# A change to a kernel

A Trainium2 kernel in raw Bass. Each change is traced through the code before it is run; then its result is given, and at the end why.

## The inputs

From the reference program:

~~~python
D_MODEL = 1024
BATCH = 1
SEQ = 256
DEPTH = 4
N_MIXERS = 3
N_A_LAYERS = (DEPTH + 2) // 3
N_B_LAYERS = (DEPTH + 1) // 3
N_C_LAYERS = DEPTH // 3
RMS_EPS = 1e-6
CONV_W = 3
NA_HEAD_DIM = 64
NA_HEADS = D_MODEL // NA_HEAD_DIM
GRID_W = 64
NA_MAX_ROWS = 8
NA_COLS = 16
NA_QCOLS = 16
NA_SPAN = NA_QCOLS + NA_COLS
HYENA_ORDER = 2
HYENA_BANDS = 16
HYENA_EMB = 1 + 2 * HYENA_BANDS
HYENA_FILTER_HIDDEN = 64
HYENA_DECAY_TARGET = 1e-2
HYENA_FAST_DECAY = 0.3
HYENA_SLOW_DECAY = 1.5
FFN_HIDDEN = ((8 * D_MODEL + 3 * 256 - 1) // (3 * 256)) * 256
DEPTH_2 = 1
N_META = 16
CHUNK = 128
META_PAD = (-N_META) % CHUNK
RET_HEADS = 8
RET_DK = 64
RET_DV = 128
RET_QK_W = RET_HEADS * RET_DK
RET_V_W = RET_HEADS * RET_DV
MLA_HEADS = 8
MLA_Q_RANK = 384
MLA_KV_RANK = 256
MLA_NOPE = 64
MLA_ROPE = 32
MLA_DV = 64
MLA_QK = MLA_NOPE + MLA_ROPE
D_FF = ((-(-8 * D_MODEL // 3) + 255) // 256) * 256
ROPE_BASE = 10000.0
GN_EPS = 1e-5
D_IN = int(sum(SPLIT_SIZES))
def setup_inputs(seed=0):
    out = dict(first_inputs(seed))
    for name, value in second_inputs(seed + 1).items():
        if name != "x":
            out[name + "_2"] = value
    return out
def setup_inputs(seed=0):
    import zlib
    import numpy as np
    out = dict(_drawn_inputs(seed))
    spreads = {}
    factors = {'b_q_norm_g': 8.0,
     'b_k_norm_g': 8.0,
     'b_rpb': 8.0,
     'c_short_b': 7.004,
     'c_f_b1': 8.0,
     'c_f_b2': 8.0,
     'c_f_freq': 8.0,
     'norm_mix_w_2': 8.0,
     'ret_gn_w_2': 8.0,
     'mla_q_norm_w_2': 8.0,
     'mla_kv_norm_w_2': 8.0,
     'norm_ffn_w_2': 7.53}
    for name, (base, spread) in spreads.items():
        noise = np.random.default_rng([zlib.crc32(name.encode()), seed]).standard_normal(out[name].shape)
        drawn = base * np.exp(spread * noise) if base else spread * noise
        out[name] = __import__('jax').numpy.asarray(drawn.astype(out[name].dtype))
    for name, factor in factors.items():
        out[name] = (out[name] * factor).astype(out[name].dtype)
    return out
~~~

## The kernel

This version passes the check below. Parts that the changes do not touch are left out, as marked.

~~~python
import math
from contextlib import ExitStack
import numpy as np
import concourse.bass as bass
from concourse import mybir
F32 = mybir.dt.float32
F32R = mybir.dt.float32r
ALU = mybir.AluOpType
ACT = mybir.ActivationFunctionType
AXX = mybir.AxisListType.X
P = 128
D = 1024
C = D // P
SEQ, META = 256, 16
L = SEQ + META
FF = 2816
FC = FF // P
DEPTH = 4
K8, K11 = 8, FC // 2
# ... lines 20 to 56 left out
class Phase:
    def __init__(self, name, panels, k, panel0, tile0, bank0, tiles, block0):
        self.name, self.n, self.k, self.p0, self.t0, self.b0 = name, panels, k, panel0, tile0, bank0
        self.tiles, self.block0 = tiles, block0
def plan():
    out, p, t, b, at = {}, 0, 0, 0, {K8: 0, K11: 0}
    seq = []
    for layer in range(DEPTH):
        seq += [(f"in{layer}", 24, K8, 24), (f"out{layer}", 8, K8, 8), (f"up{layer}", 2 * FC, K8, 2 * FC),
                (f"down{layer}", 16, K11, 8)]
    seq += [("in_ret", 24, K8, 24), ("in_mla", 6, K8, 6), ("in_gate", 16, K8, 16), ("ret_out", 8, K8, 8),
            ("mla_out", 4, K8, 8), ("w_o", 8, K8, 8), ("up4", 2 * FC, K8, 2 * FC), ("down4", 16, K11, 8)]
# ... lines 69 to 76 left out
PH, ORDER, PANELS = plan()
RTAB = {"center": 0, "rot": P, "cos": 2 * P, "sin": 2 * P + L}
NRTAB = 2 * P + 2 * L
RW = 512
ROFF = (2 * P, P, 0)
MTAB = {"rot": 0, "cos": P, "sin": P + L}
NMTAB = P + 2 * L
HC = 512
HJ = HC // P
YBASE = {"in0": 0, "in1": 8, "in2": 16, "in3": 24, "ret": 32, "mla": 40, "mrg": 44}
# ... lines 87 to 93 left out
class Chain:
    def __init__(self, eng, sem):
        self.eng, self.sem, self.n = eng, sem, 0
    def __call__(self, ins):
        self.n = self.n + 1
        ins.then_inc(self.sem, 1)
        self.eng.wait_ge(self.sem, self.n)
def build(nc, a, out):
    ctx = ExitStack()
    def sem(name):
        return ctx.enter_context(nc.semaphore(name))
    def sb(name, shape, dt=F32):
        return ctx.enter_context(nc.sbuf_tensor(name, shape, dt))
    def overlay(scope, parts):
        got = {}
        with ExitStack() as stage:
            for name, shape, dt in parts:
                got[name] = stage.enter_context(nc.sbuf_tensor(f"{scope}_{name}", shape, dt))
        return got
# ... lines 113 to 115 left out
    x = sb("x", [P, C, L])
    hyx = overlay("hyx", [("ab", [P, 2, 2, HC], F32), ("ut", [P, 2, HC], F32)])
    mlx = overlay("mlx", [("s", [P, 3, 2, L], F32), ("pt", [P, 2, 3, SEQ], F32)])
    xh = sb("xh", [P, C, L], F32R)
    xl = sb("xl", [P, C, L], F32R)
# ... lines 121 to 123 left out
    sumsq = sb("sumsq", [P, L])
    square = sb("square", [P, 2, L])
    root = sb("root", [P, L])
    rinv = sb("rinv", [P, L])
    mean_sq = sb("mean_sq", [P, L])
    newton = sb("newton", [P, L])
    gate = sb("gate", [P, 2, L])
    silu = sb("silu", [P, 2, L])
    up = sb("up", [P, 2, L])
    hid = sb("hid", [P, 2, L])
    filt_hid = sb("filt_hid", [P, SEQ])
    bank = [ctx.enter_context(nc.psum_tensor(f"bank{i}", [P, 512], F32)) for i in range(8)]
    start = overlay("start", [("conv", [P, 40 * 256], F32), ("filt_in", [EMB, SEQ + P], F32),
                              ("filt_w2", [FHID, P], F32), ("filt_x", [P, SEQ], F32)])
    filt_in, filt_w2, filt_x = start["filt_in"], start["filt_w2"], start["filt_x"]
    ffn = overlay("ffn", [("hh", [P, FC, L], F32R), ("hl", [P, FC, L], F32R)])
    Y = [("yh", [P, C, L], F32R), ("yl", [P, C, L], F32R)]
    cm = overlay("conv", Y + [("c", [P, C, SEQ], F32), ("cv", [P, C, SEQ], F32), ("cu", [P, 2, SEQ + 2], F32)])
    at = overlay("att", Y + [("qkv", [P, 24, SEQ], F32), ("sq", [P, 4, SEQ], F32), ("km", [NH, SEQ], F32),
                             ("kt", [NH, SEQ], F32), ("kr", [NH, SEQ], F32), ("qm", [P, 2 * NH], F32),
                             ("qt", [P, 2 * NH], F32), ("qr", [P, 2 * NH], F32), ("gain", [P, 1], F32),
# ... lines 145 to 152 stand in the diff
                    ("ge", [P, SEQ + RH * RW], F32), ("sd", [P, 2, 3, SEQ], F32)]
    rt = overlay("ret", rt_parts + [("vt", [P, 3, D], F32), ("tab", [P, NRTAB], F32)])
    rx = overlay("rel", rt_parts + [("rel", [P, 2, RW], F32), ("e2", [P, 2, RW], F32), ("lg", [P, 2, RH], F32),
                                    ("dec", [P, 2, RH], F32)])
    RETY = [("retyh", [P, C, L], F32R), ("retyl", [P, C, L], F32R)]
    ML0 = RETY + [("yh", [P, 4, L], F32R), ("yl", [P, 4, L], F32R)]
    gate_rows = rt["ge"][:, 0:16 * SEQ].rearrange("p (j n) -> p j n", j=16)
    latents = rt["t"][:, 8:14, :]
    keys_roped = rt["t"][:, 14:16, :]
    def decay_of(h):
        return rt["ge"][:, SEQ + RW * h:SEQ + RW * h + RW]
# ... lines 164 to 169 left out
    ml = overlay("mla", ML0 + [("c", [P, 6, L], F32), ("kr", [P, 2, L], F32),
                               ("q", [P, 2, SEQ], F32), ("pad", [P, 8 * L - 2 * SEQ], F32),
                               ("res", [P, C, SEQ], F32), ("qraw", [P, SEQ], F32), ("k", [P, 2, L], F32),
                               ("mx", [P, 3, 2], F32), ("sm", [P, 3, 2], F32), ("rs", [P, 3, 2], F32),
                               ("pad2", [P, RH * SEQ - SEQ - 2 * L - 18], F32), ("g", [P, 16, SEQ], F32),
# ... lines 175 to 177 left out
    def filter_parts(n):
        if n == 1:
            return [hy["frY"][:, 2 * p:2 * p + 2, :] for p in range(2)]
        return [hy["ab"][:, p] if n else hy["H"][:, 1, 2 * p:2 * p + 2, :] for p in range(2)]
    def magnitudes(n):
        return hy["H"][:, n % 2, 0:2, :]
# ... lines 184 to 189 left out
    pair = gate[:].rearrange("p a b -> p (a b)")[:, 0:HC]
    middle = square[:].rearrange("p a b -> p (a b)")[0:1, 0:HC]
    mg = overlay("mrg", ML0 + [("yh2", [P, C, L], F32R), ("yl2", [P, C, L], F32R), ("r", [P, C, SEQ], F32)])
# ... lines 193 to 197 left out
    A = slice(META, L)
    B = slice(0, L)
# ... lines 200 to 204 left out
    loaded = [sem(f"panel_loaded{i}") for i in range(RING)]
    start_loaded = sem("start_loaded")
    filt_loaded = sem("filt_loaded")
    panel_hi, panel_lo, panel_used = sem("panel_hi"), sem("panel_lo"), sem("panel_used")
    bank_free = sem("proj_bank_free")
    x_hi, x_lo = sem("x_hi"), sem("x_lo")
    norm_total, root_ready, rinv_ready = sem("norm_total"), sem("root_ready"), sem("rinv_ready")
    squared, sum_added = sem("squared"), sem("sum_added")
    gate_silu, hid_ready, hid_hi, hid_lo = sem("gate_silu"), sem("hid_ready"), sem("hid_hi"), sem("hid_lo")
    y_ready, y_hi, y_lo = sem("y_ready"), sem("y_hi"), sem("y_lo")
    dve_chain, act_chain, pool_chain = sem("dve_chain"), sem("act_chain"), sem("pool_chain")
    eps_set = sem("eps_set")
    filt_ps, filt_arg, filt_sin = sem("filt_ps"), sem("filt_arg"), sem("filt_sin")
# ... lines 218 to 224 stand in the diff
    ms = {s: sem(f"mla_{s}") for s in ("loaded", "tab", "uv", "squared", "sums", "ln", "mean", "rr", "normed", "krot", "kr", "vps", "vt",
                                       "qps", "qraw", "rot", "q", "kps", "k", "scores", "max", "exp", "p",
                                       "turned", "pt", "out")}
    gate_on = sem("gate_on")
    first_squares = sem("first_squares")
    conv_in, first_tap = sem("conv_in"), sem("first_tap")
    out_ready, stored = sem("out_ready"), sem("stored")
    SUMS = C + 1
    block = ctx.enter_context(nc.Block())
    ATT_V = [(PH["in1"].b0 + 16) % 4, (PH["in1"].b0 + 17) % 4]
# ... lines 235 to 250 left out
    def _(sp):
        sp.dma_start(x[:, :, A], a["xT"]).then_inc(start_loaded, 16)
        sp.dma_start(x[:, :, 0:META], a["metaT"]).then_inc(start_loaded, 16)
        sp.dma_start(vec[:], a["vec"]).then_inc(start_loaded, 16)
        sp.dma_start(con[:], a["con"]).then_inc(start_loaded, 16)
        sp.dma_start(filt_in[:], a["filt_in"]).then_inc(filt_loaded, 16)
        sp.dma_start(filt_w2[:], a["filt_w2"]).then_inc(filt_loaded, 16)
        def panels(ph, first, n):
            src, width = (a["w8"], K8 * P) if ph.k == K8 else (a["w11"], K11 * P)
            def one(i, j):
                p = ph.p0 + first + j + 4 * i
                slot = (ph.p0 + first + j) % RING
                if ph.p0 + first >= RING:
                    sp.wait_ge(panel_lo, p - RING + 1)
                sp.dma_start(raw[:, slot, 0:width], src[ph.block0 + first + j + 4 * i]).then_inc(loaded[slot], 16)
            if n >= 8:
                with sp.Fori(0, n // 4) as i:
                    for j in range(4):
                        one(i, j)
                for j in range(n % 4):
                    one(n // 4, j)
# ... lines 272 to 289 stand in the diff
                panels(ph, 0, 4)
                panels(ph, 4, 20)
            elif name == "up0":
                panels(ph, 0, 8)
                sp.dma_start(at["tab"][:], a["att_tab"]).then_inc(na["loaded"], 16)
                for q in range(4):
# ... lines 296 to 320 stand in the diff
                sp.dma_start(rx["rel"][:], a["ret_rel"]).then_inc(re["loaded"], 16)
                sp.dma_start(rx["dec"][:], a["decays"].broadcast_to([P, 2, RH])).then_inc(re["loaded"], 16)
                sp.dma_start(rt["tab"][:], a["ret_tab"]).then_inc(re["tab"], 16)
                panels(ph, 0, ph.n)
            elif name == "in_gate":
                panels(ph, 0, 4)
                sp.wait_ge(re["vps"], 8)
                sp.wait_ge(re["roped"], 8)
                sp.dma_start(ml["tab"][:], a["mla_tab"]).then_inc(ms["tab"], 16)
                panels(ph, 4, 4)
                panels(ph, 8, 3)
                sp.wait_ge(re["scores"], 2)
                for i in range(2):
                    sp.dma_start(uv[i], a["uv"][:, i, :]).then_inc(ms["uv"], 16)
                panels(ph, 11, 5)
                sp.wait_ge(re["yps"], RH)
                sp.wait_ge(re["sd"], RH)
                sp.dma_start(ml["uq"][:], a["uq"]).then_inc(ms["loaded"], 16)
                sp.dma_start(ml["uk"][:], a["uk"]).then_inc(ms["loaded"], 16)
            else:
                panels(ph, 0, ph.n)
        for m in range(C):
            sp.wait_ge(out_ready, m + 1)
            sp.dma_start(out[:, m, :], x[:, m, A]).then_inc(stored, 16)
        sp.wait_ge(stored, 16 * C)
    @block.tensor
    def _(pe):
        def panel(ph, i, j, hi, lo, cols, ready, place=None):
            slot = (ph.p0 + j) % RING
            pe.wait_ge(panel_lo, ph.p0 + j + 1 + 4 * i)
            if ph.name == "mla_out":
                groups = [(2 * j, range(4)), (2 * j + 1, range(4))]
            elif ph.k == K11:
# ... lines 354 to 357 left out
            for tile, ks in groups:
# ... lines 359 to 361 left out
                elif ph.k == K11 and j % 2 == 0:
                    pe.wait_ge(bank_free, ph.t0 + tile + 3 + 2 * i)
                elif ph.k == K8:
                    pe.wait_ge(bank_free, ph.t0 + tile + 1 + (8 if ph.name == "mla_out" else 4) * i)
                for k in ks:
# ... lines 367 to 369 left out
                    first = k == 0
                    last = k == (FC - 1 if ph.k == K11 else len(ks) - 1)
                    pe.matmul(ps, whi[:, slot, wc], hi[:, k, cols], start=first, stop=False)
# ... lines 373 to 375 left out
            mm.then_inc(panel_used, 1)
        def first_panels(ph, hi, lo, cols, ready, norm, norm_cols):
            for j in range(2):
                pe.wait_ge(panel_lo, ph.p0 + j + 1)
                pe.wait_ge(bank_free, ph.t0 + j + 1)
            for k in range(K8):
# ... lines 382 to 384 left out
                for j in range(2):
                    slot = (ph.p0 + j) % RING
# ... lines 387 to 391 left out
                    if k == K8 - 1:
                        mm.then_inc(panel_used, 1)
# ... lines 394 to 402 left out
        def product(name, hi, lo, cols, ready, norm=None):
            ph = PH[name]
            rounds, first = ph.n // 4, 0
            if norm is not None:
# ... lines 407 to 409 left out
                first = 1
            if rounds - first > 1:
                with pe.Fori(first, rounds) as i:
                    for j in range(4):
                        panel(ph, i, j, hi, lo, cols, ready)
            else:
                for i in range(first, rounds):
# ... lines 417 to 428 left out
        def attention(norm):
# ... lines 430 to 482 left out
            def weigh_values(u):
# ... lines 484 to 486 left out
                if u % 2 == 0 and g >= 2:
                    pe.wait_ge(y_lo, YBASE["in1"] + 2 * g - 2)
# ... lines 489 to 496 left out
            def out_slices(k0, n):
                po = PH["out1"]
                if k0 == 0:
                    pe.wait_ge(bank_free, tiles_out(ph))
                    pe.wait_ge(panel_lo, po.p0 + 2)
                for k in range(k0, k0 + n):
                    pe.wait_ge(y_lo, YBASE["in1"] + k + 1)
                    for j in range(2):
                        slot = (po.p0 + j) % RING
# ... lines 506 to 510 left out
                        if k == C - 1:
                            mm.then_inc(panel_used, 1)
# ... lines 513 to 539 left out
        def hyena(norm):
            def filters(n):
                pe.wait_ge(hs["ws"], n + 1)
                if n == 1:
                    pe.wait_ge(hs["wings"], 1)
                    pe.wait_ge(hs["middle"], 1)
                    pe.wait_ge(hs["inv"], 1)
                for r in range(2):
                    if n >= 2:
                        pe.wait_ge(hs["Y"], 2 * (n - 2) + r + 1)
                    for part in range(2):
                        rows = slice(FHID * part, FHID * part + FHID)
                        mm = pe.matmul(bank[4 + 2 * part + r][:], filt_hid[rows, r * P:(r + 1) * P], pair[rows, :],
                                       start=True, stop=True)
                    mm.then_inc(hs["F"], 1)
            def filter_sums(n):
                pe.wait_ge(hs["am"], n + 1)
                if n >= 2:
                    pe.wait_ge(hs["z"], HJ * (n - 1))
                for j in range(HJ):
                    for r in range(2):
                        mm = pe.matmul(sum_bank(n)[:, j:j + 1], magnitudes(n)[:, r, j * P:(j + 1) * P], ones[:, 0:1],
                                       start=r == 0, stop=r == 1)
                mm.then_inc(hs["norm"], 1)
            def filter_spectra(n, which=range(5)):
                for i in which:
                    part, r = ((0, 0), (0, 1), (1, 0), (1, 1), (0, 0))[i]
                    if i >= 3:
                        pe.wait_ge(hs["even"], 2 * n + i - 2)
                    rows = slice(0, P if i < 4 else 1)
                    pe.matmul(spectrum_bank(n, i)[rows, :], hy["hdft"][:, i * P:i * P + rows.stop],
                              filter_parts(n)[part][:, r, :], start=True, stop=True).then_inc(hs["Hps"], 1)
            def turn(u):
                pe.wait_ge(hs["middle"], u + 1)
                pe.wait_ge(hs["inv"], u + 1)
# ... lines 575 to 581 left out
            def out_slices(ks):
                po = PH["out2"]
                for k in ks:
                    pe.wait_ge(y_lo, YBASE["in2"] + k + 1)
                    for j in range(3):
                        if k == 0:
                            pe.wait_ge(panel_lo, po.p0 + j + 1)
                            pe.wait_ge(bank_free, po.t0 + j + 1)
                        slot = (po.p0 + j) % RING
                        ps = bank[(po.b0 + j) % 4][:, 0:SEQ]
                        wc = slice(k * P, (k + 1) * P)
                        pe.matmul(ps, whi[:, slot, wc], hy["yh"][:, k, A], start=k == 0, stop=False)
                        pe.matmul(ps, whi[:, slot, wc], hy["yl"][:, k, A], start=False, stop=False)
                        mm = pe.matmul(ps, wlo[:, slot, wc], hy["yh"][:, k, A], start=False, stop=k == C - 1)
                        if k == C - 1:
                            mm.then_inc(panel_used, 1)
            ph = PH["in2"]
            first_panels(ph, xh, xl, A, (x_lo, C * norm), norm, A)
            for j in range(2, 4):
# ... lines 601 to 615 stand in the diff
            turn(0)
            for u in range(4):
                pe.wait_ge(hs["ut"], u + 1)
                if u < 3:
                    pe.wait_ge(hs["ab"], 2 * u + 4)
                for i, f in enumerate((0, 2, 1, 3)):
                    for r in range(2):
                        mm = pe.matmul(bank[4 + f][:], hy["fdft"][:, r, f * P:(f + 1) * P], hy["ut"][:, r, :],
                                       start=r == 0, stop=r == 1)
                    if i % 2:
                        mm.then_inc(hs["U"], 1)
                if u in (1, 2):
                    filter_sums(u + 1)
                    filter_spectra(u + 1)
                if u < 2:
                    filters(u + 2)
# ... lines 632 to 636 left out
                pe.wait_ge(hs["Y"], 2 * u + 2)
                pe.wait_ge(hs["wings"], min(u + 2, 4))
                for j in range(HJ):
                    if j == 2 and u < 3:
                        pe.wait_ge(hs["ut"], u + 2)
                    for i in range(4):
                        mm = pe.matmul(back_bank(u, j)[:, 0:SEQ], hy["frY"][:, i, j * P:(j + 1) * P], hy["idft"][:, i, :],
# ... lines 644 to 728 left out
        def latent():
# ... lines 730 to 750 left out
            for t in range(MH + 4):
# ... lines 752 to 761 left out
                if 2 <= t < 10:
                    if t == 2:
                        pe.wait_ge(y_lo, YBASE["ret"] + C)
# ... lines 765 to 777 left out
                if 0 <= h < MH:
                    pe.wait_ge(ms["pt"], h + 1)
                    if h >= 2 and h % 2 == 0:
                        pe.wait_ge(y_lo, YBASE["mla"] + h // 2)
# ... lines 782 to 807 left out
            pe.wait_ge(y_lo, YBASE["mla"] + 4)
# ... lines 809 to 811 left out
        norm = 0
        for layer, kind in enumerate(KINDS):
            if kind == "attention":
                attention(norm)
            elif kind == "hyena":
# ... lines 817 to 823 left out
            if kind == "conv":
                product(f"out{layer}", bufs["yh"], bufs["yl"], A, (y_lo, YBASE[f"in{layer}"]))
            product(f"up{layer}", xh, xl, A, (x_lo, C * norm), norm)
            norm += 1
            product(f"down{layer}", ffn["hh"], ffn["hl"], A, (hid_lo, FC * layer))
# ... lines 829 to 833 left out
        product("w_o", mg["yh2"], mg["yl2"], A, (y_lo, YBASE["mrg"]))
        product("up4", xh, xl, A, (x_lo, C * norm), norm)
        norm += 1
        product("down4", ffn["hh"], ffn["hl"], A, (hid_lo, FC * DEPTH))
        total(norm, A)
        assert norm + 1 == NORMS
    def steps(eng, ph, first, n, step, chain=None, per=0, ahead=4, loop=True):
        crossing = first + n == ph.n and ph.next_k != ph.k
# ... lines 842 to 863 left out
    def _(act):
        link = Chain(act, act_chain)
        def split_hi(ph, first, i, j, k):
            if k is None:
                return
            p = ph.p0 + first + j
            act.wait_ge(loaded[p % RING], 16 * (p // RING + 2) + 16 * i)
            act.wait_ge(panel_used, p + 1 + 4 * i)
# ... lines 872 to 876 left out
        def only_split(ph, first=0, n=None):
            def step(i, j, k):
                split_hi(ph, first, i, j, k)
            steps(act, ph, first, ph.n if n is None else n, step)
        def residual_split(ph, gain, norm, cols):
            half = ph.k == K11
            def step(i, j, k):
                m = j // 2 + 2 * i if half else j + 4 * i
                if not half or j % 2:
# ... lines 886 to 889 left out
                    nc.scalar.activation(square[:, (j // 2 if half else j) % 2, cols], x[:, m, cols],
# ... lines 891 to 896 left out
        def first_taps(ph, first, n):
            def step(i, j, k):
                m = j + 4 * i
                split_hi(ph, first, i, j, k)
                if ph.name == "in2":
                    act.wait_ge(bank_free, ph.t0 + j + 5 + 4 * i)
                    src, dst, bias = hy["rawz"][:, j % 2, 0:SEQ], hy["z"][:, m, :], v("c_bias", m)
                else:
                    act.wait_ge(conv_in, TAPS[ph.name] - (24 if ph.name == "in3" else 0) + j + 1 + 4 * i)
                    src, dst, bias = cm["cu"][:, j % 2, 0:SEQ], cm["cv"][:, m, :], 0.0
                nc.scalar.activation(dst, src, ACT.Identity, bias=bias,
                                     scale=conv_tap(ph.name, m)).then_inc(first_tap, 1)
            steps(act, ph, first, n, step)
            return step
        def gates(ph, ffn_index, cols):
            w = slice(0, cols.stop - cols.start)
            g0 = ffn_index * FC
# ... lines 914 to 923 left out
        def y_high(ph, first, n, dst, cols, ready0):
            w = slice(0, cols.stop - cols.start)
            def step(i, j, k):
                split_hi(ph, first, i, j, k)
                act.wait_ge(y_ready, ready0 + j + 1 + 4 * i)
                nc.scalar.copy(dst[:, j + 4 * i, cols], hid[:, j % 2, w]).then_inc(y_hi, 1)
            steps(act, ph, first, n, step)
# ... lines 931 to 970 left out
        def hyena():
            def magnitudes_of(n):
                act.wait_ge(hs["ab"], 2 * n + 2)
                for part in range(2):
                    ab = nc.scalar.activation(hy["H"][:, n % 2, 2 * part:2 * part + 2, :], filter_parts(n)[part],
                                              ACT.Abs)
                ab.then_inc(hs["abs"], 1)
            def even_parts(n, with_middle=True):
                act.wait_ge(hs["norm"], n + 1)
                for part in range(2):
                    act.wait_ge(hs["Hps"], 5 * n + 2 * part + 1)
                    nc.scalar.copy(hy["H"][:, n % 2, 2 * part + 1, :],
                                   spectrum_bank(n, 2 * part)[:]).then_inc(hs["even"], 1)
                if with_middle:
                    middle_part(n)
            def middle_part(n):
                act.wait_ge(hs["Hps"], 5 * n + 5)
                nc.scalar.copy(middle, spectrum_bank(n, 4)[0:1, :]).then_inc(hs["middle"], 1)
            def edges(n):
                H = hy["H"][:, n % 2]
                act.wait_ge(hs["wings"], n + 1)
                act.wait_ge(hs["middle"], n + 1)
                link(nc.scalar.copy(H[:, 4, :], H[:, 0, :]))
                link(nc.scalar.copy(H[0:1, 4, :], H[0:1, 1, :]))
                nc.scalar.copy(H[0:1, 1, :], middle).then_inc(hs["H"], 1)
            def turned(u):
# ... lines 997 to 1013 stand in the diff
                    even_parts(u + 1)
                turned(u + 1)
                if u:
                    edges(u + 1)
                if u < 2:
                    magnitudes_of(u + 2)
        def decay(h):
            if h >= 2:
                act.wait_ge(re["E"], h - 1)
            nc.scalar.activation(decay_of(h), rx["rel"][:, 0, :], ACT.Exp, scale=rx["lg"][:, 0, h:h + 1])
            nc.scalar.activation(rx["e2"][:, h % 2, :], rx["rel"][:, 1, :], ACT.Exp,
                                 scale=rx["lg"][:, 1, h:h + 1]).then_inc(re["e"], 1)
        def retention_in():
# ... lines 1027 to 1032 left out
            for g in range(4):
                decay(2 * g)
                decay(2 * g + 1)
# ... lines 1036 to 1143 left out
        norm = 0
        for layer, kind in enumerate(KINDS):
# ... lines 1146 to 1148 left out
            if kind == "conv":
# ... lines 1150 to 1152 left out
                first_taps(ph, 8, 8)
# ... lines 1154 to 1156 left out
            elif kind == "attention":
# ... lines 1158 to 1186 left out
    def _(pool):
        link = Chain(pool, pool_chain)
        pool.wait_ge(start_loaded, 64)
        def mask_bias():
# ... lines 1191 to 1194 left out
            for h in range(NH):
                pool.wait_ge(panel_lo, PH["up0"].p0 + 26 + h)
                nc.gpsimd.tensor_tensor(bias[:, h], bias[:, h], mask, ALU.add).then_inc(bias_masked, 1)
        mask_bias()
    def dve_steps(*args):
        steps(nc.vector, *args, ahead=3)
    @block.vector
    def _(dve):
        link = Chain(dve, dve_chain)
        V = nc.vector
        def split_lo(ph, first, i, j, k):
            if k is None:
                return
            p = ph.p0 + first + j + 3
# ... lines 1209 to 1226 left out
        def residual(ph, gain, cols, norm, next_cols):
            w = slice(0, cols.stop - cols.start)
            V.memset(sumsq[:], 0.0).then_inc(sum_added, 1)
            def step(i, j, k):
                half = ph.k == K11
                m = j // 2 + 2 * i if half else j + 4 * i
                tile = (ph.t0 + (j // 2 if half else j)) - ph.t0
                if not half or j % 2:
                    dve.wait_ge(panel_used, ph.p0 + j + 1 + 4 * i)
# ... lines 1236 to 1238 left out
                if not half or j % 2:
# ... lines 1240 to 1243 left out
                    V.tensor_tensor(sumsq[:, next_cols], sumsq[:, next_cols],
                                    square[:, (j // 2 if half else j) % 2, next_cols], ALU.add).then_inc(sum_added, 1)
            dve_steps(ph, 0, ph.n, step)
        def scaled(ph, first, n, dst, keep=None):
            def step(i, j, k):
                m = j + 4 * i
                t = ph.t0 + first + j
                dve.wait_ge(panel_used, ph.p0 + first + j + 1 + 4 * i)
                d = dst(j, m)
                cols = A if d.shape[-1] == SEQ else B
                V.tensor_tensor(d, bank[(ph.b0 + first + j) % 4][:, 0:d.shape[-1]], rinv[:, cols],
# ... lines 1255 to 1258 left out
                split_lo(ph, first, i, j, k)
            return step
        def feed_forward(ph, index, cols):
            w = slice(0, cols.stop - cols.start)
            g0 = index * FC
# ... lines 1264 to 1267 left out
            def step(i, j, k):
                s = j // 2
                dve.wait_ge(panel_used, ph.p0 + j + 1 + 4 * i)
# ... lines 1271 to 1284 left out
            dve_steps(ph, 0, ph.n, step)
        def short_conv(layer):
            ph, ai = PH[f"in{layer}"], layer // 3
            link(V.memset(cm["cu"][:], 0.0))
            dve_steps(ph, 0, 8, scaled(ph, 0, 8, lambda j, m: cm["c"][:, m, :]))
            if layer == 0:
                filter_argument(0)
            def conv_step(i, j, k):
# ... lines 1293 to 1295 left out
                dve.wait_ge(panel_used, ph.p0 + 8 + j + 1 + 4 * i)
# ... lines 1297 to 1305 left out
            dve_steps(ph, 8, 8, conv_step, link, 8)
            ready0, y0 = YR[f"in{layer}"], YBASE[f"in{layer}"]
            def step(i, j, k):
                m = j + 4 * i
                dve.wait_ge(panel_used, ph.p0 + 16 + j + 1 + 4 * i)
# ... lines 1311 to 1317 left out
                V.tensor_tensor(cm["yl"][:, m, A], hid[:, j % 2, 0:SEQ], cm["yh"][:, m, A].bitcast(F32),
                                ALU.subtract).then_inc(y_lo, 1)
            dve_steps(ph, 16, 8, step)
        def y_from_bank(bufs, c, ps, cols, y0, order=lambda ap: ap):
# ... lines 1322 to 1326 left out
            V.tensor_tensor(yl, ps, yh.bitcast(F32), ALU.subtract).then_inc(y_lo, 1)
        def attention():
            ph = PH["in1"]
            def evict(m, b):
                dve.wait_ge(panel_used, ph.p0 + m + 1)
# ... lines 1332 to 1387 left out
            for t in range(12):
# ... lines 1389 to 1399 left out
                if t >= 5 and t % 2:
                    g = (t - 5) // 2
                    dve.wait_ge(na["out"], 2 * g + 2)
                    for i in range(2):
                        y_from_bank(at, 2 * g + i, bank[ATT_O[g % 2]][:, SEQ * i:SEQ * i + SEQ], A, YBASE["in1"],
                                    by_column)
        def hyena():
            ph = PH["in2"]
            link(V.memset(hy["rawz"][:], 0.0))
            def conv_step(i, j, k):
                m = j + 4 * i
                rz, z = hy["rawz"][:, j % 2], hy["z"][:, m, :]
                dve.wait_ge(panel_used, ph.p0 + j + 1 + 4 * i)
                V.tensor_tensor(rz[:, 1:SEQ + 1], bank[(ph.b0 + j) % 4][:, 0:SEQ], rinv[:, A],
                                ALU.mult).then_inc(bank_free, 1)
                split_lo(ph, 0, i, j, k)
                dve.wait_ge(first_tap, TAPS["in2"] + j + 1 + 4 * i)
                for t in (1, 2):
# ... lines 1418 to 1429 stand in the diff
                        e = V.tensor_tensor(filter_parts(n)[part][:, r, :], bank[4 + 2 * part + r][:],
                                            hy["decay"][:, r, :], ALU.mult)
                    e.then_inc(hs["ab"], 1)
            def filter_magnitudes(n):
                dve.wait_ge(hs["abs"], n + 1)
                H = hy["H"][:, n % 2]
                link(V.memset(H[0:1, 2, :], 0.0))
                V.tensor_tensor(magnitudes(n), H[:, 0:2, :], H[:, 2:4, :], ALU.max).then_inc(hs["am"], 1)
            def inverse_sum(n):
                dve.wait_ge(hs["norm"], n + 1)
                V.reciprocal(hy["inv"][:, n % 2, :], sum_bank(n)[:, 0:HJ]).then_inc(hs["inv"], 1)
            def wings(n):
                H = hy["H"][:, n % 2]
                dve.wait_ge(hs["even"], 2 * n + 1)
                dve.wait_ge(hs["Hps"], 5 * n + 2)
                V.tensor_tensor(H[:, 0, :], H[:, 1, :], spectrum_bank(n, 1)[:], ALU.add)
                V.tensor_tensor(H[:, 1, :], H[:, 1, :], spectrum_bank(n, 1)[:], ALU.subtract)
                dve.wait_ge(hs["even"], 2 * n + 2)
                dve.wait_ge(hs["Hps"], 5 * n + 4)
                V.tensor_tensor(H[:, 2, :], H[:, 3, :], spectrum_bank(n, 3)[:], ALU.add)
# ... lines 1450 to 1466 stand in the diff
                H, Yv = hy["H"][:, n % 2], hy["frY"]
                dve.wait_ge(hs["H"], n + 1)
                link(V.memset(H[0:1, 2, :], 0.0))
                for f in range(2):
                    dve.wait_ge(hs["U"], 2 * n + f + 1)
                    ur, us = bank[4 + f][:], bank[6 + f][:]
                    hc, hsn, hx = H[:, f, :], H[:, 2 + f, :], H[:, 4 if f == 0 else 1, :]
                    V.tensor_tensor(Yv[:, f, :], ur, hc, ALU.mult)
                    link(V.tensor_tensor(hy["t1"][:], us, hsn, ALU.mult))
                    link(V.tensor_tensor(Yv[:, f, :], Yv[:, f, :], hy["t1"][:], ALU.subtract))
                    V.tensor_tensor(Yv[:, 2 + f, :], us, hx, ALU.mult)
                    link(V.tensor_tensor(hy["t1"][:], ur, hsn, ALU.mult))
                    V.tensor_tensor(Yv[:, 2 + f, :], Yv[:, 2 + f, :], hy["t1"][:], ALU.add).then_inc(hs["Y"], 1)
                    dve.wait_ge(hs["Y"], 2 * n + f + 1)
                if n == 0:
                    wing_weights(2)
                if n in (1, 2):
                    inverse_sum(n + 1)
                    wings(n + 1)
                if n < 2:
                    decayed(n + 2)
                for j in range(HJ):
                    cc = half * HJ + j
# ... lines 1490 to 1492 left out
                    dve.wait_ge(hs["inv"], n + 1)
                    dve.wait_ge(hs["back"], 4 * n + j + 1)
                    link(V.scalar_tensor_tensor(out=t, in0=back_bank(n, j)[:, 0:SEQ], scalar=hy["inv"][:, n % 2, j:j + 1],
# ... lines 1496 to 1499 left out
                    if order:
                        y_from_bank(hy, cc, dst, A, YBASE["in2"])
                if n == 0:
                    wing_weights(3)
                if n < 2:
                    filter_magnitudes(n + 2)
        def retention():
# ... lines 1507 to 1510 left out
            dve_steps(ph, 0, 4, scaled(ph, 0, 4, lambda j, m: rt["t"][:, m, A]))
            dve.wait_ge(re["lg"], 1)
            V.tensor_scalar(rx["lg"][:], rx["lg"][:], -1.0, None, ALU.mult).then_inc(re["lg"], 1)
            dve_steps(ph, 4, 4, scaled(ph, 4, 4, lambda j, m: rt["t"][:, 4 + m, :]))
            for g in range(4):
                f = 8 + 4 * g
                dve_steps(ph, f, 4, scaled(ph, f, 4, lambda j, m, f=f: rt["t"][:, f + m, B if f < 16 else A]))
# ... lines 1518 to 1520 left out
            cos, sin = (rt["tab"][:, RTAB[s]:RTAB[s] + L] for s in ("cos", "sin"))
# ... lines 1522 to 1561 left out
        def gate_tile(j):
            dve.wait_ge(panel_used, GATE.p0 + j + 1)
            V.tensor_tensor(gate_rows[:, j, :], bank[gate_place(j)[0]][:, Q], rinv[:, A], ALU.mult).then_inc(bank_free, 1)
            split_lo(GATE, 0, 0, j, K8)
        def retention_out(h):
# ... lines 1567 to 1571 left out
            y_from_bank(rt, h, hid[:, h % 2, Q], A, YBASE["ret"])
# ... lines 1573 to 1585 left out
        def key_rope():
            cos, sin = (ml["tab"][0:MQK, MTAB[s]:MTAB[s] + L] for s in ("cos", "sin"))
# ... lines 1588 to 1594 left out
        def latent():
            cos, sin = (ml["tab"][0:MQK, MTAB[s]:MTAB[s] + L] for s in ("cos", "sin"))
# ... lines 1597 to 1603 left out
            for t in range(MH + 5):
                h = t - 5
                if 0 <= h < MH and h % 2:
                    dve.wait_ge(ms["out"], h + 1)
                    y_from_bank(ml, h // 2, bank[2][:, Q], A, YBASE["mla"])
# ... lines 1609 to 1618 left out
                if 2 <= t < 10:
                    j = t - 2
                    dve.wait_ge(panel_used, ph_ro.p0 + j + 1)
# ... lines 1622 to 1666 left out
        norm = 0
        for layer, kind in enumerate(KINDS):
# ... lines 1669 to 1674 left out
            elif kind == "attention":
# ... lines 1676 to 1691 left out
        for j in range(4):
            dve.wait_ge(panel_used, ph_mo.p0 + j + 1)
# ... lines 1694 to 1700 left out
            for u in range(2):
                m = 2 * j + u
                dve.wait_ge(y_hi, YBASE["mrg"] + m + 1)
                V.tensor_tensor(mg["yl2"][:, m, A], hid[:, u, Q], mg["yh2"][:, m, A].bitcast(F32),
                                ALU.subtract).then_inc(y_lo, 1)
# ... lines 1706 to 1715 left out
def shape_constants():
# ... lines 1717 to 1734 left out
    def rope(rows, half, first):
        inv = (f(10000.0) ** (-np.arange(half, dtype=f) / f(half))).astype(f)
        ang = (np.arange(L, dtype=f)[:, None] * inv[None]).astype(f)
        cos, sin, rot = np.ones((P, L), f), np.zeros((P, L), f), np.zeros((P, P), f)
# ... lines 1739 to 1766 left out
    hdft = np.zeros((P, 4 * P + 4), f)
# ... lines 1768 to 1770 left out
    fdft = np.concatenate([fcos, fsin], 1).astype(f).reshape(2, P, -1).transpose(1, 0, 2)
# ... lines 1772 to 1775 left out
    idft = np.concatenate([icos, isin], 0).astype(f).reshape(4, P, SEQ).transpose(1, 0, 2)
# ... lines 1777 to 1782 left out
    decay = np.exp(-tt[:, None] * deltas).astype(f)[steps].reshape(2, P, D).transpose(1, 0, 2)
    return con, att, ret, rel, mla, fdft, hdft, idft, z[steps].T, decay
def lay_out(w):
# ... lines 1786 to 1827 left out
    con, att_tab, ret_tab, ret_rel, mla_tab, fdft, hdft, idft, zT, decay = shape_constants()
# ... lines 1829 to 1844 left out
def kernel(**inputs):
# ... lines 1846 to 1849 left out
    args = {n: nc.dram_tensor(f"in_{n}", t.shape, mybir.dt.from_np(t.dtype), kind="ExternalInput").ap()
# ... lines 1851 to 1855 left out
~~~

## The check

Each version is built for the chip and then run in the instruction-level simulator with its race detector on. The run must end, and the outputs must be finite and agree with the reference within bounds. A version can fail by a data race, a semaphore race, a deadlock, NaN or inf, wrong values, a read of memory that it has not written, or a refusal by the build. The simulator fills memory that was never written with NaN and refuses most reads of bytes that still belong to an earlier tile.

## Change 1, to the kernel above

~~~diff
--- before.py
+++ after.py
@@ -145,8 +145,9 @@
                              ("bias", [P, 8, 4, P], F32), ("tab", [P, NATAB], F32), ("s", [P, 3, 4, P], F32),
                              ("pt", [P, 2, 4, P], F32), ("vt", [P, 8, 4, P], F32), ("mx", [P, 3, 4], F32),
                              ("sm", [P, 3, 4], F32), ("rs", [P, 3, 4], F32)])
-    hy = overlay("hy", Y + [("z", [P, 24, SEQ], F32), ("rawz", [P, 2, SEQ + 2], F32),
-                            ("H", [P, 2, 5, HC], F32), ("frY", [P, 4, HC], F32), ("t1", [P, HC], F32),
+    hy = overlay("hy", Y + [("z", [P, 24, SEQ], F32), ("rawz", [P, 2, SEQ + 2], F32), ("t1", [P, HC], F32),
+                            ("pad", [P, 2 * FC * L - 2 * C * L - 24 * SEQ - 2 * (SEQ + 2) - HC], F32),
+                            ("H", [P, 2, 5, HC], F32), ("frY", [P, 4, HC], F32),
                             ("fdft", [P, 2, 2 * SEQ], F32), ("hdft", [P, 4 * P + 4], F32), ("idft", [P, 4, SEQ], F32),
                             ("decay", [P, 2, HC], F32), ("w3", [P, 2, HC], F32), ("inv", [P, 2, HJ], F32)]) | hyx
     rt_parts = Y + [("t", [P, 24, L], F32), ("yc", [P, RH, SEQ], F32), ("var", [P, RH, SEQ], F32),
@@ -218,7 +219,7 @@
     bias_loaded, bias_masked = sem("bias_loaded"), sem("bias_masked")
     na = {s: sem(f"na_{s}") for s in ("loaded", "squared", "sums", "k_root", "k_inv", "spread", "k_ready", "q_root",
                                       "q_ready", "vps", "vt", "scores", "biased", "exp", "p", "turned", "pt", "out")}
-    hs = {s: sem(f"hy_{s}") for s in ("tables", "hdft", "filter_in", "ws", "F", "ab", "abs", "am", "norm", "inv", "Hps", "even",
+    hs = {s: sem(f"hy_{s}") for s in ("tables", "decay_in", "filter_in", "ws", "F", "ab", "abs", "am", "norm", "inv", "Hps", "even",
                                       "middle", "wings", "H", "turned", "ut", "U", "Y", "back", "z")}
     re = {s: sem(f"ret_{s}") for s in ("loaded", "tab", "lg", "e", "E", "silu", "rot", "roped", "vps", "vt", "scores",
                                        "sd", "yps", "squared", "yc", "vps2", "var", "rr")}
@@ -272,18 +273,22 @@
             else:
                 for j in range(n):
                     one(0, j)
-        def filter_inputs(n):
+        def filter_weights(n):
             half, order = n % 2, n // 2
             for r in range(2):
                 sp.dma_start(hy["w3"][FHID * r:FHID * r + FHID, :, :],
                              a["filt_w3"][:, 2 * order:2 * order + 2, half * HC:(half + 1) * HC])\
                     .then_inc(hs["filter_in"], 16)
-            sp.dma_start(hy["decay"][:], a["decay"][:, :, half * HC:(half + 1) * HC])\
-                .then_inc(hs["filter_in"], 16)
-        def more_filter_inputs(n):
+        def filter_decay(n):
+            half = n % 2
+            sp.dma_start(hy["decay"][:], a["decay"][:, :, half * HC:(half + 1) * HC]).then_inc(hs["decay_in"], 16)
+        def more_filter_inputs(n, ph, first):
+            sp.wait_ge(hs["ws"], n)
+            filter_weights(n)
+            panels(ph, first, 1)
             sp.wait_ge(hs["ab"], 2 * n)
-            sp.wait_ge(hs["ws"], n)
-            filter_inputs(n)
+            filter_decay(n)
+            panels(ph, first + 1, 1)
         for name in ORDER:
             ph = PH[name]
             if name == "in0":
@@ -296,25 +301,32 @@
                     panels(ph, 8 + 4 * q, 4)
                     sp.dma_start(at["bias"][:, 2 * q:2 * q + 2], a["bias"][:, 2 * q:2 * q + 2]).then_inc(bias_loaded, 16)
                 panels(ph, 24, ph.n - 24)
+            elif name == "up1":
+                panels(ph, 0, 8)
+                sp.wait_ge(y_lo, YBASE["in1"] + C)
+                sp.dma_start(hy["hdft"][:], a["hdft"]).then_inc(hs["tables"], 16)
+                panels(ph, 8, 4)
+                filter_weights(0)
+                panels(ph, 12, 4)
+                filter_decay(0)
+                panels(ph, 16, 4)
+                sp.dma_start(hy["idft"][:], a["idft"]).then_inc(hs["tables"], 16)
+                for r in range(2):
+                    panels(ph, 20 + 4 * r, 4)
+                    sp.dma_start(hy["fdft"][:, r], a["fdft"][:, r]).then_inc(hs["tables"], 16)
+                panels(ph, 28, ph.n - 28)
             elif name == "in2":
-                panels(ph, 0, 4)
-                sp.wait_ge(panel_used, ph.p0)
-                sp.dma_start(hy["hdft"][:], a["hdft"]).then_inc(hs["hdft"], 16)
-                filter_inputs(0)
-                panels(ph, 4, 4)
-                sp.dma_start(hy["idft"][:], a["idft"]).then_inc(hs["tables"], 16)
-                panels(ph, 8, 4)
-                sp.dma_start(hy["fdft"][:, 0], a["fdft"][:, 0]).then_inc(hs["tables"], 16)
-                panels(ph, 12, 2)
-                more_filter_inputs(1)
-                panels(ph, 14, 4)
-                sp.dma_start(hy["fdft"][:, 1], a["fdft"][:, 1]).then_inc(hs["tables"], 16)
-                panels(ph, 18, 3)
-                more_filter_inputs(2)
-                panels(ph, 21, 3)
+                panels(ph, 0, 13)
+                more_filter_inputs(1, ph, 13)
+                panels(ph, 15, 6)
+                more_filter_inputs(2, ph, 21)
+                panels(ph, 23, 1)
             elif name == "out2":
                 panels(ph, 0, 4)
-                more_filter_inputs(3)
+                sp.wait_ge(hs["ws"], 3)
+                filter_weights(3)
+                sp.wait_ge(hs["ab"], 6)
+                filter_decay(3)
                 panels(ph, 4, 4)
             elif name == f"down{DEPTH - 1}":
                 sp.wait_ge(panel_used, PH[f"up{DEPTH - 1}"].p0)
@@ -601,15 +613,14 @@
                 panel(ph, 0, j, xh, xl, A, None)
             for p in range(4, 24):
                 panel(ph, p // 4, p % 4, xh, xl, A, None)
-                if p in (8, 15):
-                    filters(p // 15)
-                elif p in (12, 19):
-                    pe.wait_ge(hs["hdft"], 16)
-                    filter_sums(p // 19)
-                    filter_spectra(p // 19, range(3))
-                elif p in (13, 20):
-                    filter_spectra(p // 20, range(3, 5))
-            pe.wait_ge(hs["tables"], 48)
+                if p in (4, 12):
+                    filters(p // 12)
+                elif p in (8, 16):
+                    pe.wait_ge(hs["tables"], 64)
+                    filter_sums(p // 16)
+                    filter_spectra(p // 16, range(3))
+                elif p in (9, 17):
+                    filter_spectra(p // 17, range(3, 5))
             for done in ("wings", "middle", "inv"):
                 pe.wait_ge(hs[done], 2)
             pe.wait_ge(bank_free, tiles_out(PH["in2"]))
@@ -997,17 +1008,17 @@
                 act.wait_ge(hs["turned"], u + 1)
                 nc.scalar.copy(hy["ut"][:, 0, :], bank[2][:])
                 nc.scalar.copy(hy["ut"][:, 1, :], bank[3][:]).then_inc(hs["ut"], 1)
-            tap = first_taps(PH["in2"], 0, 8)
-            for p in range(8, 24):
+            tap = first_taps(PH["in2"], 0, 4)
+            for p in range(4, 24):
                 tap(p // 4, p % 4, K8)
-                if p in (10, 17):
-                    magnitudes_of(p // 17)
-                elif p in (12, 19):
-                    even_parts(p // 19, False)
-                elif p in (13, 20):
-                    middle_part(p // 20)
-                elif p in (15, 22):
-                    edges(p // 22)
+                if p in (6, 14):
+                    magnitudes_of(p // 14)
+                elif p in (8, 16):
+                    even_parts(p // 16, False)
+                elif p in (9, 17):
+                    middle_part(p // 17)
+                elif p in (11, 19):
+                    edges(p // 19)
             turned(0)
             for u in range(3):
                 if u:
@@ -1418,12 +1429,13 @@
                     link(V.scalar_tensor_tensor(out=z, in0=rz[:, t:t + SEQ],
                                                 scalar=vec[:, bass.ds(VEC["c_conv"] + t * 24 + m, 1)], in1=z,
                                                 op0=ALU.mult, op1=ALU.add))
-            dve_steps(ph, 0, 8, conv_step, link, 8)
+            dve_steps(ph, 0, 4, conv_step, link, 8)
             def wing_weights(n):
-                dve.wait_ge(hs["filter_in"], 48 * (n + 1))
+                dve.wait_ge(hs["filter_in"], 32 * (n + 1))
                 V.scalar_tensor_tensor(out=pair, in0=hy["w3"][:, 1, :], scalar=con[:, CON["sign"]:CON["sign"] + 1],
                                        in1=hy["w3"][:, 0, :], op0=ALU.mult, op1=ALU.add).then_inc(hs["ws"], 1)
             def decayed(n):
+                dve.wait_ge(hs["decay_in"], 16 * (n + 1))
                 for r in range(2):
                     dve.wait_ge(hs["F"], 2 * n + r + 1)
                     for part in range(2):
@@ -1450,17 +1462,17 @@
                 V.tensor_tensor(H[:, 3, :], spectrum_bank(n, 3)[:], H[:, 3, :],
                                 ALU.subtract).then_inc(hs["wings"], 1)
             wing_weights(0)
-            for p in range(8, 24):
+            for p in range(4, 24):
                 conv_step(p // 4, p % 4, K8)
-                if p in (9, 16):
-                    decayed(p // 16)
-                elif p in (11, 18):
-                    filter_magnitudes(p // 18)
-                elif p in (13, 20):
-                    inverse_sum(p // 20)
-                elif p in (14, 21):
-                    wings(p // 21)
-                if p == 14:
+                if p in (5, 13):
+                    decayed(p // 13)
+                elif p in (7, 15):
+                    filter_magnitudes(p // 15)
+                elif p in (9, 17):
+                    inverse_sum(p // 17)
+                elif p in (10, 18):
+                    wings(p // 18)
+                elif p == 11:
                     wing_weights(1)
             for n in range(4):
                 half, order = n % 2, n // 2
~~~

### Trace

1. Hunks in order.
- `hy` overlay: `t1` moves forward, `pad` is added, and `H`, `frY` and the tables move back.
- `hs`: `hdft` goes and `decay_in` comes.
- SP helpers: `filter_inputs` splits into `filter_weights` (2 DMAs on `filter_in`) and `filter_decay` (1 DMA on `decay_in`).
- SP `up1` is a new branch; `in2` and `out2` are reordered.
- PE: filter work moves to p = 4, 8, 9, 12, 16, 17, and the table wait becomes 64.
- ACT: first 4 taps in `steps`, then p = 6, 8, 9, 11, 14, 16, 17, 19.
- DVE: 4 steps, then p = 5, 7, 9, 10, 11, 13, 15, 17, 18; the waits become `32 * (n + 1)` and `16 * (n + 1)`.

2. Layout. `ffn` holds 2·22·272 = 11968 words. `hy` has Y 4352, z 6144, rawz 516 and t1 512, 11524 in all, so pad = 444 and `H` starts at word 11968, just past `ffn`. Rounding inside the allocator could only push `H` later. The end is 11968 + 5120 + 2048 + 1024 + 516 + 1024 + 1024 + 1024 + 8 = 23756 words. The printed parts of `rt` alone give 4352 + 6528 + 2048 + 2048 + 4352 + 1536 + 3072 + 800 = 24736, so `hy` is not the largest overlay and the total does not grow.

3. Early DMAs in `up1`. Do they hit live bytes? The feed-forward of layer 1 uses `ffn["hh"]`/`["hl"]`, below word 11968; `hdft`, `w3`, `decay`, `idft` and `fdft` lie above. The other tenant is `att`. SP waits `y_lo, YBASE["in1"] + C` = 16. The last `y_from_bank` follows `dve.wait_ge(na["out"], 2 * g + 2)`, so PE's reads of `pt` and `vt` are behind it, as are the softmax reads that feed them. What remains for `out1` reads `yh`/`yl` at the front of the overlay. Later table DMAs come after that wait in SP's own stream.

4. Can the `y_lo` wait hang? `up1` panels 0..7 are issued first, and everything attention and `out1` need is already issued. It cannot block its own producer.

5. Panel counts. `up1`: 8+4+4+4+4+4+16 = 44 = 2·22. `in2`: 13+1+1+6+1+1+1 = 24. `panels(ph, 0, 13)` loops 3 rounds of 4 and then calls `one(3, 0)`, panel 12. Slots advance by 4 per round, consistent with ACT's `16 * (p // RING + 2) + 16 * i`, which fits RING = 4.

6. Removed waits. `sp.wait_ge(panel_used, ph.p0)` stood before the table loads in `in2`; with the tables above `ffn`, the `y_lo` wait in `up1` (step 3) takes its place. `pe.wait_ge(hs["hdft"], 16)` and the wait for 48 become 64 at p = 8. The four DMAs `hdft`, `idft` and two `fdft` give exactly 64, so a full count means all have landed.

7. `filter_in`. Batch n adds 32. Batch n+1 is issued only after `sp.wait_ge(hs["ws"], n+1)`, which DVE raises after passing `32 * (n + 1)`, so no batch lends increments to another's wait. The same `ws` wait protects `w3` from overwriting. `decay_in`: batch n+1 waits `ab` ≥ 2(n+1), raised twice per `decayed(n)`, after its reads of `decay`. Batch 3 in `out2` waits `ws` 3 and `ab` 6, the same rules.

8. First filter by hand. PE does panel 4, then `filters(0)` waits `ws` 1, which DVE raises after steps 0..3, needing only panels 0..3. DVE step 5 needs panel 5, issued after `filters(0)`; `decayed(0)` waits `decay_in` 16 and `F`. ACT tap 6, then `magnitudes_of(0)` waits `ab` 2. DVE step 7, then `filter_magnitudes(0)`. PE panel 8, sums, spectra 0..2. ACT tap 8 then `even_parts`; PE panel 9 then spectra 3, 4, waiting `even` 1 and 2. ACT tap 9 then `middle_part`, `Hps` 5. DVE 9 inverse, 10 wings. ACT 11 edges. Every event of the first filter on PE, ACT and DVE moves by exactly −4 against the old positions, so no new cycle appears among these three.

9. Second filter: everything moves by −3, including `wing_weights(1)` from 14 to 11. PE at 12 waits `ws` 2, `wings` 1, `middle` 1, `inv` 1, all raised by DVE 11 and ACT 9. Last uses at 17, 18 and 19 are before 24.

10. SP pressure. Panel 12 needs `panel_lo` of panel 8, split at DVE step 5. Then `ws` 1 is already up, weights(1) go out, panel 13, `ab` 2 (DVE 5), decay(1), panel 14. DVE step 11 splits lo of panel 14 and then needs `filter_in` 64: available. ACT step 5 needs only about panel 9, so SP's `ab` wait starves nobody. For n = 2: panel 20 needs lo 16 (DVE 13); `ws` 2 rises at 11 and `ab` 4 at 13, with `decay_in` 32 issued before panel 14. No cycle.

11. Do `filters(0)` at p = 4 hit banks 4 to 7 while the norm total is still read? The total's bank is not printed. Yet `panel` for tile 4 waits `bank_free` for an `in2` eviction, which multiplies by `rinv`, so the total was consumed already. `pair` lies in `gate`, whose feed-forward readers precede DVE's `in2` work through `gate_silu`. `middle` in `square` is written after tap 9, long after the square sums.

12. Overwrites of `pair`: `wing_weights(1)` follows `decayed(0)`, which waited `F` 2; (2) follows `decayed(1)`; (3) follows `decayed(2)`. `magnitudes_of(1)` overwrites `filter_parts(0)` in `H[:, 1]`; ACT waited `Hps` 5 in `middle_part(0)`, so PE's reads ended. `t1` now lies inside old `hl`; its first use follows all `in2` panels, hence `down1`.

13. In `dve_steps(ph, 0, 4, conv_step, link, 8)` the body of `steps` is left out. Two links per step times 4 gives the unchanged 8 per round, and n = 4 is used elsewhere without a chain. No fault is visible there.

14. `out2`: `wing_weights(3)` needs `filter_in` 128, released by `ws` 3 from `wing_weights(2)` in the n = 0 turn; `decayed(2)` needs `decay_in` 48, issued in `in2`; `decayed(3)` needs 64, after `ab` 6. Closed.

15. No fault found. The riskiest new access is the `hdft` DMA during `up1` over old `att` bytes, closed by `sp.wait_ge(y_lo, YBASE["in1"] + C)`, with `hdft` itself beyond `ffn`. The residue of doubt is the unprinted `steps` body and attention's unseen readers. The forecast is a pass.

Verdict before the run: it passes the check (chance of passing: 86 in 100).

### Result

The version passed the check.

## Why change 1 passed

A near version deadlocked:

~~~text
DeadlockException: Deadlock detected!
simulate(): machine quiescent with 7 timeline(s) still parked — deadlock:
  Core 0: DVE waits for ACT, ACT waits for SP, SP waits for DVE.
  The program has branches, so an instruction said to be still to come may never run.
  Core 0: DVE is stuck at I-12905 (TensorScalarPtr, kernel.py:1426): first_tap (Sem219) is 30 and must be >= 31. ACT I-9516 (Activation, kernel.py:915) would add 1, but comes 2 instructions after I-9513, where ACT is stuck; 5 more instructions would add to it.
[cut]
~~~

From that version to this one:

~~~diff
--- before.py
+++ after.py
@@ -323,6 +323,9 @@
                 panels(ph, 23, 1)
             elif name == "out2":
-                panels(ph, 0, 2)
-                more_filter_inputs(3, ph, 2)
+                panels(ph, 0, 4)
+                sp.wait_ge(hs["ws"], 3)
+                filter_weights(3)
+                sp.wait_ge(hs["ab"], 6)
+                filter_decay(3)
                 panels(ph, 4, 4)
             elif name == f"down{DEPTH - 1}":
~~~

The tightest place is the start of `out2` on SP. ACT splits panels four ahead, as `act.wait_ge(loaded[p % RING], 16 * (p // RING + 2) + 16 * i)` shows for four slots. So steps 20 to 23 of `in2` need `out2` panels 0 to 3. In `first_taps` the split comes before the tap, and DVE's conv step waits for that tap.

SP then waits `sp.wait_ge(hs["ws"], 3)`. The third `ws` comes from `wing_weights(2)` in turn n = 0, after all 24 `in2` steps on DVE. The line `panels(ph, 0, 4)` ahead of that wait hands over all four panels, so `in2` can finish.

The near version had `panels(ph, 0, 2)` and then `more_filter_inputs(3, ph, 2)`, which waits for `ws` 3 before panel 2. ACT's step 22 needs that panel. The message agrees: DVE lacks `first_tap` 31, ACT is stuck two instructions before its increment, and the ring is DVE, ACT, SP. If `TAPS["in2"]` is 8 (its value is not printed), 31 is exactly step 22. That SP's wait is the one on `ws` is likely, since the message is cut there.

The deciding rule comes from the code: a panel needed before an event may not be queued behind SP's wait for that event. Inside `in2` the waits are for `ws` 1 and 2 and `ab` 2 and 4, which steps 3, 11, 5 and 13 raise early enough. A chip run of either version is not run.

The trace in hindsight. The forecast was right. Steps 7, 8 and 10 carried it: the semaphore totals, the uniform shift and SP's order inside `in2`. Step 14 closed `out2` with "released by `ws` 3 from `wing_weights(2)`" but never asked which `out2` panels the end of `in2` needs first; that is the risk the near version fell to.

Step 8 is false in "needing only panels 0..3". ACT splits panel 7 before tap 3, and DVE's step 3 splits the low part of panel 6, so panels up to 7 must be loaded; SP issues 0 to 12 before its first wait on a filter semaphore, so the conclusion stands.

Steps 3, 11 and 13 leaned on left-out attention readers, the bank of the norm total and the body of `steps`. The pass settles these doubts for the simulator only.

To carry over. When waits are placed among ring loads on one queue, check for each wait whether its producer still needs a later load, counting the consumers' look-ahead across the phase boundary (here four panels of `out2` needed inside `in2`).
